# A change to a kernel

A Trainium2 kernel in raw Bass. Each change is traced through the code before it is run; then its result is given, and at the end why.

## The inputs

From the reference program:

~~~python
D_MODEL = 1024
BATCH = 1
SEQ = 512
DEPTH = 2
N_A = DEPTH // 2
N_B = DEPTH - N_A
POOL_WINDOWS = (2, 4, 8, 16)
POOL_GROUP = D_MODEL // len(POOL_WINDOWS)
N_HEADS = 16
HEAD_DIM = 64
N_KV_GROUPS = 4
HEADS_PER_GROUP = N_HEADS // N_KV_GROUPS
CMP_STRIDE = 16
CMP_LEN = 2 * CMP_STRIDE
CMP_HIDDEN = 128
SLC_BLOCK = 64
N_SELECT = 16
WINDOW = 512
Q_BLOCK = 64
N_BRANCH = 3
ROPE_THETA = 500000.0
ROT_DIM = HEAD_DIM // 4
D_FF = 2816
CONV_W = 3
PLE_DIM = 256
EPS = 1e-6
NEG = -1e30
FORCE_SCORE = 1e4
N_Q_HEADS = 8
N_KV_HEADS = 2
GROUP = N_Q_HEADS // N_KV_HEADS
WINDOW_2 = 128
ATTN_BLOCK = WINDOW_2
Q_WIDTH = N_Q_HEADS * HEAD_DIM
KV_WIDTH = N_KV_HEADS * HEAD_DIM
NUM_BUCKETS = 32
MAX_DISTANCE = 128
CONV_CHANNELS = D_MODEL // 2
CONV_WIDTH = 31
EVEN_IN = Q_WIDTH + 2 * KV_WIDTH + 2 * CONV_CHANNELS
EVEN_CAT = Q_WIDTH + CONV_CHANNELS
LRU_WIDTH = D_MODEL
LRU_HEADS = 8
LRU_BLOCK = LRU_WIDTH // LRU_HEADS
LRU_CONV_WIDTH = 4
RG_LRU_C = 8.0
RMS_EPS = 1e-6
LN_EPS = 1e-5
def setup_inputs(seed=0):
    out = dict(first_inputs(seed))
    for name, value in second_inputs(seed + 1).items():
        if name != "x":
            out[name + "_2"] = value
    return out
def setup_inputs(seed=0):
    import zlib
    import numpy as np
    out = dict(_drawn_inputs(seed))
    spreads = {}
    factors = {'norm_kv': 4.431,
     'cmp_pos_k': 8.0,
     'ffn_conv_b': 2.669,
     'norm_ple': 5.079,
     'norm_ffn1_2': 4.685,
     'norm_mix_2': 3.375,
     'norm_ffn2_2': 5.568,
     'attn_sinks_2': 27.675,
     'conv_ln_g_2': 22.066,
     'conv_ln_b_2': 22.727,
     'gate_a_b_2': 47.764,
     'gate_x_b_2': 31.503,
     'norm_final_2': 22.041,
     'conv_b_b_2': 8.0,
     'lru_conv_b_2': 4.387,
     'rel_bias_2': 3.17}
    for name, (base, spread) in spreads.items():
        noise = np.random.default_rng([zlib.crc32(name.encode()), seed]).standard_normal(out[name].shape)
        drawn = base * np.exp(spread * noise) if base else spread * noise
        out[name] = jnp.asarray(drawn.astype(out[name].dtype))
    for name, factor in factors.items():
        out[name] = (out[name] * factor).astype(out[name].dtype)
    return out
~~~

## The kernel

This version passes the check below. Parts that the changes do not touch are left out, as marked.

~~~python
from contextlib import ExitStack
import concourse.bass as bass
import numpy as np
from concourse import mybir
F32 = mybir.dt.float32
F32R = mybir.dt.float32r
BF16 = mybir.dt.bfloat16
I32 = mybir.dt.int32
ALU = mybir.AluOpType
ACT = mybir.ActivationFunctionType
AX = mybir.AxisListType.X
P = 128
T = 512
NT = T // P
D = 1024
ND = D // P
DFF = 2816
NF = DFF // P
HALF_F = NF // 2
SLOT = 16
# ... lines 21 to 23 left out
HD = 64
QK_SCALE = HD ** -0.5
# ... lines 26 to 28 left out
CS = 16
NCMP = T // CS - 1
NC = 32
TAPS = 31
PAD = 3
CC = 4
# ... lines 35 to 49 left out
VC, _at = {}, 0
for _name, _n in VEC_LIST:
    VC[_name] = _at
    _at += _n
NVEC = _at
# ... lines 55 to 64 left out
J0, TILES, SEGS_BEFORE = {}, [], [0]
for _name, _jobs, _tiles, _segs in STAGES:
    J0[_name] = len(TILES)
# ... lines 68 to 76 left out
PREP_OF = {n: i for i, n in enumerate(PREPS)}
H_COUNT = {}
_at = 0
for _name in PREPS:
    H_COUNT[_name] = _at
    if _name in GAIN:
        _at += ND
ACC_READS = {"pool": 0, "up": 44, "down": 0, "ple": 16, "kproj": 8, "vproj": 4, "gates": 2, "qproj": 8, "wout": 0,
             "ein": 12, "einv": 5, "rec": 8, "lgate": 0, "ogate": 8}
FREE0, _at = {}, 4
for _name, _, _, _ in STAGES:
    FREE0[_name] = _at
    _at += ACC_READS[_name.rstrip("0123456789")]
STAGE_ORDER = []
# ... lines 91 to 97 left out
NEXT_PREP = {"pool": "up0", "down0": "ple0", "ple0": "kv", "wout0": "up1", "down1": "ple1", "ple1": "final1",
             "final1": "up2", "down2": "mixe", "wout1": "up3", "down3": "up4", "down4": "mixo", "wout2": "up5",
             "down5": "final2"}
BAND = P + CS
# ... lines 102 to 115 stand in the diff
    return sum(NT - kb for kb in USES[x]) * P
def use_at(x, kb):
    return sum(NT - k for k in USES[x] if k < kb) * P
# ... lines 119 to 121 left out
def x_before(prep):
    return ND * PREP_OF[prep]
# ... lines 124 to 133 left out
def build(nc, a, stop_after=None):
    with ExitStack() as ctx:
        def sb(name, shape, dt=F32, to=ctx):
            return to.enter_context(nc.sbuf_tensor(name, shape, dt))
        def sem(name):
            return ctx.enter_context(nc.semaphore(name))
        x = sb("x", [P, ND, T])
        with ExitStack() as part:
# ... lines 142 to 147 stand in the diff
        w_hi = [sb(f"w_hi{s}", [P, SLOT * P], F32R) for s in range(2)]
        w_lo = [sb(f"w_lo{s}", [P, SLOT * P], F32R) for s in range(2)]
        vec = sb("vec", [P, NVEC])
        rs = sb("rs", [P, T])
        sq_sum = sb("sq_sum", [P, T])
# ... lines 153 to 155 left out
        sq = sb("sq", [P, T])
        silu_g = sb("silu_g", [P, T])
        hid = sb("hid", [P, 2, T])
        ones = sb("ones", [P, P])
        ident = sb("ident", [P, P])
        eps = sb("eps", [P, 2])
# ... lines 162 to 176 left out
        with ExitStack() as part:
# ... lines 178 to 207 left out
            with ExitStack() as sub:
                rcos = sb("rcos", [P, T], to=sub)
                rsin = sb("rsin", [P, T], to=sub)
# ... lines 211 to 231 stand in the diff
            rc = sb("rc", [P, ND, T], to=part)
            ra = sb("ra", [P, ND, T], to=part)
# ... lines 234 to 238 left out
        bank = [ctx.enter_context(nc.psum_tensor(f"bank{i}", [P, T], F32)) for i in range(8)]
        STAT, CONV_A, CONV_G, MISC, LN = 4, 5, 6, 7, 7
# ... lines 241 to 245 left out
        w_hi_done, w_lo_done = sem("w_hi_done"), sem("w_lo_done")
        const_set = sem("const_set")
        ident_set = sem("ident_set")
        seg_done = sem("seg_done")
        acc_free = sem("acc_free")
        x_ready = sem("x_ready")
        h_hi_done, h_lo_done = sem("h_hi_done"), sem("h_lo_done")
# ... lines 253 to 268 left out
        rs_turned, rs_col_done = sem("rs_turned"), sem("rs_col_done")
# ... lines 270 to 281 left out
        qk_done, max_done, nmax_done, exp_done = sem("qk_done"), sem("max_done"), sem("nmax_done"), sem("exp_done")
        fac_done, scaled, scaled_a, turned = sem("fac_done"), sem("scaled"), sem("scaled_a"), sem("turned")
        kept_v, kept_a, pv_done = sem("kept_v"), sem("kept_a"), sem("pv_done")
# ... lines 285 to 291 stand in the diff
        lam_vec, lam_act, lgate_done, g_sig, lru_act, lru_vec, lru_pool = (
# ... lines 293 to 298 stand in the diff
        enabled = STAGE_ORDER if stop_after is None else STAGE_ORDER[:STAGE_ORDER.index(stop_after) + 1]
        n_jobs = max([J0[s] + JOBS_OF[s] for s in enabled if s in J0])
# ... lines 301 to 304 left out
        def _(sp):
# ... lines 306 to 309 left out
            sp.dma_start(vec[:], a["vec"]).then_inc(vec_loaded, 16)
            def load(stage, q, u):
                j = J0[stage] + u
                n = TILES[j] * P
                if j >= 1:
                    sp.wait_ge(w_lo_done, J0[stage] + q - 1)
# ... lines 316 to 373 left out
        def _(pe):
            def three(out, wh, wl, mh, ml, first, final):
                pe.matmul(out, wh, mh, start=first, stop=False)
                pe.matmul(out, wh, ml, start=False, stop=False)
                return pe.matmul(out, wl, mh, start=False, stop=final)
            def tile_of(slot, n):
                return w_hi[slot][:, n * P:(n + 1) * P], w_lo[slot][:, n * P:(n + 1) * P]
# ... lines 381 to 439 left out
            def dense(stage, q, hi, lo, ready, base, residual=None, after=None, chunks=ND, banks=4):
                j = J0[stage] + q
                pe.wait_ge(w_lo_done, j + 1)
                for g in range(2):
                    n = 2 * q + g
                    if residual is None:
                        pe.wait_ge(acc_free, FREE0[stage] + n + 1 - banks)
                    elif n >= 4:
                        pe.wait_ge(x_ready, x_before(residual) + n - 3)
                    for k in range(ND):
                        if n == 0 and k < chunks:
                            pe.wait_ge(ready, base + k + 1)
                        mm = three(bank[n % banks][:], *tile_of(j % 2, g * ND + k), hi[:, k], lo[:, k], k == 0, k == ND - 1)
                    mm.then_inc(seg_done, 1)
                    if after is not None:
                        after(n)
# ... lines 456 to 598 left out
                def qk(u, i):
                    s, b, g = unit(u)
                    t = T_ORDER[i]
                    n, cols = (t + 1) * P, slice(t * P, (t + 1) * P)
                    if u == 0 and i == 0:
                        pe.wait_ge(k_done, 8)
                        pe.wait_ge(k_hi_done, 16)
                        pe.wait_ge(k_lo_done, 8)
                        pe.wait_ge(cs_vec, NT)
                        pe.wait_ge(acc_free, FREE0["qproj"] + 8)
                    if b == 0 and i == 0:
                        pe.wait_ge(q_lo_done, s + 1)
                    if u >= 1:
                        pe.wait_ge(u_exp, 4 * (u - 1) + i + 1)
                    out = bank[t][:, 0:n]
                    pe.matmul(out, oq[:, s, cols], kst[:, b, g, 0, 0:n], start=True, stop=False)
                    pe.matmul(out, oq[:, s, cols], kst[:, b, g, 1, 0:n], start=False, stop=False)
                    pe.matmul(bank[t][:, cols], mask_bf[:, 0], mask_bf[:, 1], start=False, stop=True).then_inc(u_qk, 1)
                def turn(u, x):
                    n = 3 * u + x
                    if x == 0:
                        pe.wait_ge(u_scaled, NT * (u + 1))
                    if n >= 2:
                        pe.wait_ge(u_lo, n - 1)
                    else:
                        pe.wait_ge(cs_lo, n + 3)
                    for kb in USES[x]:
                        for t in range(kb, NT):
                            at, to = t * (t + 1) // 2 * P + kb * P, use_at(x, kb) + (t - kb) * P
                            mm = pe.transpose(bank[4 + n % 2][:, to:to + P], probs[u % 3][:, at:at + P], ident[:])
                    mm.then_inc(u_turned, 1)
                def pv(u, x):
                    s, b, g = unit(u)
                    n, out = 3 * u + x, bank[6 + s % 2]
                    if b == 0 and x == 0 and s >= 2:
                        pe.wait_ge(o_sum, s - 1)
                    if n == 0:
                        pe.wait_ge(acc_free, FREE0["vproj"] + NT)
                    pe.wait_ge(u_lo, n + 1)
                    for kb in USES[x]:
                        at = n % SLOTS * T + use_at(x, kb)
                        wide = slice(at, at + (NT - kb) * P)
                        pe.matmul(out[:, kb * P:T], vst[:, kb, b, g], p_hi_ring[:, wide], start=b == 0 and kb == 0, stop=False)
                        mm = pe.matmul(out[:, kb * P:T], vst[:, kb, b, g], p_lo_ring[:, wide], start=False, stop=False)
                    mm.then_inc(u_pv, 1)
# ... lines 644 to 676 left out
            def even():
# ... lines 678 to 683 left out
                pe.wait_ge(w_lo_done, j + 1)
                pe.wait_ge(acc_free, FREE0["einv"] - 3)
                for k in range(ND):
                    mm = three(bank[0][:], *tile_of(j % 2, k), h_hi[:, k], h_lo[:, k], k == 0, k == ND - 1)
                mm.then_inc(seg_done, 1)
                for t in range(NT):
                    pe.wait_ge(acc_free, FREE0["einv"] + t - 2)
                    cols = slice(t * P, (t + 1) * P)
# ... lines 692 to 695 left out
                    mm.then_inc(seg_done, 1)
                pe.wait_ge(diag_vec, 1)
                turn_rs(PREP_OF["mixe"] + 1)
                pe.wait_ge(diag_in, 16)
                for i in range(4):
                    if i >= 2:
# ... lines 702 to 753 stand in the diff
                          after=lambda n: stats("mixo") if n == 0 else None)
                def lru_gates(c):
                    j = J0["lgate"]
# ... lines 757 to 767 left out
                pe.wait_ge(w_lo_done, J0["lgate"] + 1)
# ... lines 769 to 771 left out
            for stage in enabled:
# ... lines 773 to 788 left out
                elif stage == "rec":
                    odd()
                elif stage == "final2":
                    stats("final2")
                elif stage == "wout0":
# ... lines 794 to 802 stand in the diff
                        dense(stage, q, r_hi, r_lo, y_lo, 0, residual="up5")
        @block.scalar
        def _(act):
            def split_w(j, count=None, segs=None):
                if j >= n_jobs:
                    return
                act.wait_ge(w_loaded[j % 2], 16 * (j // 2 + 1) if count is None else count)
                if j >= 2:
                    act.wait_ge(seg_done, SEGS_BEFORE[j - 1] if segs is None else segs)
                n = TILES[j] * P
                act.activation(w_hi[j % 2][:, 0:n], w_raw[j % 2][:, 0:n], ACT.Copy).then_inc(w_hi_done, 1)
            def wait_apart(s, count):
                act.wait_ge(s, count)
                if not isinstance(count, int):
                    act.wait_ge(const_set, 3)
            def root(prep):
                n = PREP_OF[prep]
                act.wait_ge(stat_done, n + 1)
                act.activation(rs[:], bank[STAT][:], ACT.Sqrt, bias=eps[:, 0:1], scale=1.0 / D).then_inc(root_done, 1)
# ... lines 822 to 1014 left out
            def attention():
# ... lines 1016 to 1042 left out
                for u in range(UNITS + 6):
# ... lines 1044 to 1061 left out
                    if u == 1:
# ... lines 1063 to 1068 left out
                        for r in range(4):
                            rows = slice(32 * r, 32 * (r + 1))
                            src = vcm[rows, r % 2::2].unsqueeze(2).broadcast_to([32, 2, 2, HD])
                            to = vcw[rows, r::4, 0:HD].rearrange("p (i j) d -> p i j d", i=2)
                            act.activation(to, src, ACT.Copy).then_inc(vc_hi_done, 1)
            def residual(stage):
# ... lines 1075 to 1079 left out
            def even():
                for c in range(6):
                    split_w(J0["ein"] + c + 1)
                    if c == 0:
                        root("mixe")
# ... lines 1085 to 1134 stand in the diff
                                .then_inc(ln_act, 1)
                        for c in range(CC):
                            act.wait_ge(ln_act, 2 + c)
                            act.activation(e_hi[:, CC + c], cy[:, c], ACT.Copy).then_inc(ln_hi, 1)
            def odd():
                act.wait_ge(lam_vec, 1)
                act.activation(lt[:, 1], lt[:, 0], ACT.Exp, scale=-1.0).then_inc(lam_act, 1)
                for q in range(4):
# ... lines 1143 to 1145 left out
                    for g in range(2):
                        c = 2 * q + g
                        act.wait_ge(acc_free, FREE0["rec"] + c + 1)
                        act.activation(rc[:, c], taps_in[:, g, PAD:], ACT.Identity, bias=col("lru_b", c),
                                       scale=col("lru_w", 3 * ND + c)).then_inc(r_seed, 1)
                        act.wait_ge(r_tap, 3 * c + 3)
                        act.activation(r_hi[:, c], rc[:, c], ACT.Copy).then_inc(rc_hi, 1)
# ... lines 1153 to 1218 left out
        def _(dve):
# ... lines 1220 to 1597 left out
            def add_halves(s):
                c, half = s // 2, s % 2
                if half == 0 and c >= 2:
                    dve.wait_ge(o_lo_done, c - 1)
# ... lines 1602 to 1604 left out
            def residual(stage):
                nxt = NEXT_PREP[stage]
                for q in range(4):
                    split_w(J0[stage] + q + 1)
                    for m in (2 * q, 2 * q + 1):
                        dve.wait_ge(seg_done, SEG0[stage] + m + 1)
                        add_to_x(nxt, m, bank[m % 4][:], 1.0)
                        split_x(nxt, m)
            def final(prep, gain, done, base):
                norm_factors(prep)
                for m in range(ND):
                    dve.scalar_tensor_tensor(out=x[:, m], in0=x[:, m], scalar=col(gain, m), in1=rs[:], op0=ALU.mult,
# ... lines 1617 to 1637 stand in the diff
                    if q == 0:
                        norm_factors("mixe")
                    for n in (2 * q, 2 * q + 1):
                        dve.wait_ge(seg_done, SEG0["ein"] + n + 1)
                        c = n // 2
                        to = eq[:, n - 8] if n >= 8 else hid[:, c % 2] if n % 2 == 0 else taps_in[:, c % 2, PAD:]
                        dve.tensor_tensor(to, bank[n % 4][:], rs[:], ALU.mult).then_inc(acc_free, 1)
                    if q < 4:
# ... lines 1646 to 1732 stand in the diff
                                .then_inc(ln_lo, 1)
            def odd():
                lam = vec[:, VC["lam"]:VC["lam"] + ND]
                count = 0
                def step(ins):
                    nonlocal count
                    ins.then_inc(lam_vec, 1)
                    count += 1
                    dve.wait_ge(lam_vec, count)
# ... lines 1742 to 1844 left out
        def _(pool):
# ... lines 1846 to 1890 left out
            def attention():
# ... lines 1892 to 1894 left out
                for u in range(UNITS + 6):
                    if 1 <= u <= UNITS:
                        s, b, g = unit(u - 1)
                        st = stat4[:, (u - 1) % 2]
# ... lines 1899 to 1901 left out
                        pool.tensor_tensor(st[:, 3], st[:, 2], gates[:, :, (1 + b) * NH + s], ALU.mult).then_inc(u_fac, 1)
                        pool.wait_ge(u_fac, u)
                        for t in T_ORDER:
                            at, n = t * (t + 1) // 2 * P, (t + 1) * P
                            e = probs[(u - 1) % 3][:, at:at + n]
                            pool.tensor_scalar(e, e, st[:, 3, t:t + 1], 1.0, ALU.mult, ALU.mult).then_inc(u_scaled, 1)
                    if u >= 9 and u % 4 == 1:
                        out_lo((u - 9) // 4)
# ... lines 1910 to 1939 stand in the diff
                    for c in range(ND):
                        if k == 0:
# ... lines 1942 to 1947 left out
            for stage in enabled:
# ... lines 1949 to 1952 left out
                elif stage == "kproj":
                    rope_cos()
# ... lines 1955 to 1961 stand in the diff
                    squares(NEXT_PREP[stage])
def constants():
    c, freq = np.zeros((P, 3 * P), np.float32), np.zeros(P, np.float32)
    c[:, 0:P] = np.eye(P)
    half = HD // 8
# ... lines 1967 to 1974 left out
def pool_bands():
    since = np.arange(BAND)[None, :] - np.arange(P)[:, None]
    out = np.zeros((2, len(POOL_WINDOWS), P, BAND), np.float32)
    for g, w in enumerate(POOL_WINDOWS):
        inside = (since >= 0) & (since < w)
        count = np.minimum(np.arange(BAND) + 1, w).astype(np.float32)
# ... lines 1981 to 1985 left out
    end = CS * np.arange(NC) + 2 * CS - 1
# ... lines 1987 to 2023 left out
    cols = lambda v: np.asarray(v).reshape(-1, P).T
# ... lines 2025 to 2063 left out
    glu = np.stack([ga, gb], 1).transpose(0, 2, 1, 3, 4).reshape(4, P, SLOT * P)
# ... lines 2065 to 2099 left out
~~~

## The check

Each version is built for the chip and then run in the instruction-level simulator with its race detector on. The run must end, and the outputs must be finite and agree with the reference within bounds. A version can fail by a data race, a semaphore race, a deadlock, NaN or inf, wrong values, a read of memory that it has not written, or a refusal by the build. The simulator fills memory that was never written with NaN and refuses most reads of bytes that still belong to an earlier tile.

## Change 1, to the kernel above

~~~diff
--- before.py
+++ after.py
@@ -102,14 +102,14 @@
 HALF_POOL = SLOT * P // 2
 ROPE_FREE = [FREE0["kproj"] + 5 + _r for _r in range(4)] + [None] + [FREE0["qproj"] + 1 + _r for _r in range(8)]
 CS_SHIFTED, CS_DONE = NT + 2 * 2 + 1, NT + 2 * 7 + 1
-UNIT_ORDER_PE = (("qk", 0), ("turn", 0), ("qk", 1), ("pv", 3), ("turn", 1), ("qk", 2), ("pv", 0), ("turn", 2),
-                 ("pv", 1), ("qk", 3), ("turn", 3), ("pv", 2))
 T_ORDER = (0, 2, 3, 1)
 USES = ((0,), (1,), (2, 3))
 SLOTS = 4
 CS_BANKS = (2, 3, 4, 7)
 E_UNITS = 8
-LN_AT = (5, 7)
+E_SPANS = (4 * P, 3 * P)
+PE_TAPS = 21
+TAPS_AT, TAPS_EACH, LN_AT = 0, 5, (6, 8)
 UNITS = 2 * NH
 LAM_STEPS = 18
 def use_span(x):
@@ -142,6 +142,7 @@
             kst = sb("kst", [P, 2, NG, 2, T], F32R, to=part)
         with ExitStack() as part:
             eprobs = [sb(f"eprobs{i}", [P, NT, 2 * P], to=part) for i in range(3)]
+            eturned = [sb(f"eturned{i}", [P, 7 * P], to=part) for i in range(3)]
         h_hi = sb("h_hi", [P, ND, T], F32R)
         h_lo = sb("h_lo", [P, ND, T], F32R)
         w_raw = [sb(f"w_raw{s}", [P, SLOT * P]) for s in range(2)]
@@ -211,21 +212,27 @@
             o_f = [sb(f"o_f{i}", [P, T], to=part) for i in range(2)]
         with ExitStack() as part:
             e_hi = sb("e_hi", [P, ND, T], F32R, to=part)
-            e_lo = sb("e_lo", [P, ND, T], F32R, to=part)
-            eq = sb("eq", [P, 5, T], to=part)
-            ev = sb("ev", [P, NT, P], to=part)
-            e_rs = sb("e_rs", [P, NT], to=part)
-            ebias = sb("ebias", [P, 8, 2 * P], to=part)
-            glu = sb("glu", [P, CC, TAPS - 1 + T], to=part)
-            cy = sb("cy", [P, CC, T], to=part)
-            estat = sb("estat", [P, 2, 4, NT], to=part)
-            sinks = sb("sinks", [P, 8], to=part)
             with ExitStack() as sub:
+                ebias = sb("ebias", [P, 8, 2 * P], to=sub)
                 relb = sb("relb", [32, 8], to=sub)
                 onehot = sb("onehot", [32, BLOCK_F + 1], to=sub)
                 outside = sb("outside", [8, BLOCK_F + 1], to=sub)
                 diag = sb("diag", [8, BLOCK_F + 1], to=sub)
                 flip = sb("flip", [P, P], to=sub)
+            e_lo = sb("e_lo", [P, ND, T], F32R, to=part)
+            eq = sb("eq", [P, 4, T], to=part)
+            kz = sb("kz", [P, 2, T], to=part)
+            vz = sb("vz", [P, 2, NT, P], to=part)
+            e_rs = sb("e_rs", [P, NT], to=part)
+            glu = sb("glu", [P, CC, TAPS - 1 + T], to=part)
+            cy = sb("cy", [P, CC, T], to=part)
+            tap_diag = sb("tap_diag", [P, PE_TAPS, P], to=part)
+            eb_hi = sb("eb_hi", [P, 8, 2 * P], F32R, to=part)
+            eb_lo = sb("eb_lo", [P, 8, 2 * P], F32R, to=part)
+            ident_r = sb("ident_r", [P, P], F32R, to=part)
+            estat = sb("estat", [P, 2, 4, NT], to=part)
+            sinks = sb("sinks", [P, 8], to=part)
+            nsinks = sb("nsinks", [P, 8], to=part)
         with ExitStack() as part:
             r_hi = sb("r_hi", [P, ND, T], F32R, to=part)
             r_lo = sb("r_lo", [P, ND, T], F32R, to=part)
@@ -285,7 +292,9 @@
         o_hi_done, o_lo_done = sem("o_hi_done"), sem("o_lo_done")
         e_loaded, diag_mm, diag_vec, diag_out, diag_in, flipped, bias_kept = (
             sem(n) for n in ("e_loaded", "diag_mm", "diag_vec", "diag_out", "diag_in", "flipped", "bias_kept"))
-        glu_sig, glu_done, y_seed, y_tap, y_tap_p = (sem(n) for n in ("glu_sig", "glu_done", "y_seed", "y_tap", "y_tap_p"))
+        glu_sig, glu_done, y_seed, y_tap, y_made = (sem(n) for n in ("glu_sig", "glu_done", "y_seed", "y_tap", "y_made"))
+        bias_hi, ident_kept, taps_made, zeroed = sem("bias_hi"), sem("ident_kept"), sem("taps_made"), sem("zeroed")
+        k_kept, v_kept, sinks_neg = sem("k_kept"), sem("v_kept"), sem("sinks_neg")
         ln_add, ln_mm, ln_vec, ln_sq, ln_act, ln_hi, ln_lo = (
             sem(n) for n in ("ln_add", "ln_mm", "ln_vec", "ln_sq", "ln_act", "ln_hi", "ln_lo"))
         u_done, r_seed, r_tap, rc_hi, rc_lo = (sem(n) for n in ("u_done", "r_seed", "r_tap", "rc_hi", "rc_lo"))
@@ -293,6 +302,7 @@
             sem(n) for n in ("lam_vec", "lam_act", "lgate_done", "g_sig", "lru_act", "lru_vec", "lru_pool"))
         gel_done, y_done, y_hi, y_lo, e_norm, glu_zero = (sem(n) for n in ("gel_done", "y_done", "y_hi", "y_lo", "e_norm", "glu_zero"))
         out_ready, stored = sem("out_ready"), sem("stored")
+        squares_of = (hid[:, 0], hid[:, 1], sq[:], silu_g[:])
         def col(name, m):
             at = VC[name] + m
             return vec[:, at:at + 1] if isinstance(at, int) else vec[:, bass.ds(at, 1)]
@@ -702,52 +712,108 @@
                         pe.wait_ge(bias_kept, i - 1)
                     pe.matmul(bank[5 + i % 2][:], flip[:], ebias[:, 2 * i:2 * i + 2].rearrange("p h s -> p (h s)"),
                               start=True, stop=True).then_inc(flipped, 1)
-                pe.wait_ge(acc_free, FREE0["einv"] + 5)
                 def qk(u, t):
                     r, half = u // 2, u % 2
-                    rows = slice(half * HD, (half + 1) * HD)
                     lo, n = (0, P) if t == 0 else ((t - 1) * P, 2 * P)
+                    cols = slice(2 * P - n, 2 * P)
+                    if u == 0 and t == 0:
+                        pe.wait_ge(bias_kept, 4)
+                        pe.wait_ge(ident_kept, 1)
+                        pe.wait_ge(k_kept, 2)
+                        pe.wait_ge(v_kept, NT)
+                        pe.wait_ge(zeroed, 2)
                     if u >= 1:
-                        pe.wait_ge(scaled, 4 * (u - 1) + t + 1)
-                    pe.matmul(bank[t][:, 0:n], eq[rows, r, t * P:(t + 1) * P], eq[rows, 4, lo:lo + n],
-                              start=True, stop=True).then_inc(qk_done, 1)
-                def turn(u, t):
-                    n = 4 * u + t
-                    pe.wait_ge(e_norm, n + 1)
-                    if n >= 2:
-                        pe.wait_ge(kept_a, n - 1)
-                    for b in range(0 if t else 1, 2):
-                        mm = pe.transpose(bank[4 + t % 2][:, b * P:(b + 1) * P], eprobs[u % 3][:, t, b * P:(b + 1) * P],
-                                          ident[:])
+                        pe.wait_ge(exp_done, 5 * (u - 1) + t + 1)
+                    out = bank[t][:, 0:n]
+                    pe.matmul(out, ident_r[:], eb_hi[:, u, cols], start=True, stop=False)
+                    pe.matmul(out, ident_r[:], eb_lo[:, u, cols], start=False, stop=False)
+                    pe.matmul(out, eq[:, r, t * P:(t + 1) * P], kz[:, half, lo:lo + n], start=False, stop=True).then_inc(qk_done, 1)
+                def turn(u, x):
+                    if x == 0:
+                        pe.wait_ge(e_norm, 4 * (u + 1))
+                    if u >= 1:
+                        pe.wait_ge(kept_a, 2 * (u - 1) + x + 1)
+                    for kb in (2 * x, 2 * x + 1):
+                        for t in range(kb, min(kb + 2, NT)):
+                            to, at = (kb % 2 * 2 + t - kb) * P, P if t == kb else 0
+                            mm = pe.transpose(bank[4 + x][:, to:to + P], eprobs[u % 3][:, t, at:at + P], ident[:])
                     mm.then_inc(turned, 1)
-                def pv(u, t):
+                def pv(u, x):
                     r, half = u // 2, u % 2
-                    out = bank[6][half * HD:(half + 1) * HD, t * P:(t + 1) * P]
-                    if half == 0 and t == 0 and r:
+                    if half == 0 and x == 0 and r:
                         pe.wait_ge(o_lo_done, ND + r)
-                    pe.wait_ge(kept_a, 4 * u + t + 1)
-                    for b in range(0 if t else 1, 2):
-                        mm = pe.matmul(out, ev[:, t - 1 + b, half * HD:(half + 1) * HD],
-                                       hid[:, t % 2, b * P:(b + 1) * P], start=(b == 0 or t == 0), stop=b == 1)
+                    pe.wait_ge(kept_a, 2 * u + x + 1)
+                    for kb in (2 * x, 2 * x + 1):
+                        n, at = min(2, NT - kb) * P, x * 4 * P + kb % 2 * 2 * P
+                        mm = pe.matmul(bank[6][:, kb * P:kb * P + n], vz[:, half, kb], eturned[u % 3][:, at:at + n],
+                                       start=half == 0 and kb == 0, stop=half == 1 and kb == NT - 1, skip_group_check=True)
                     mm.then_inc(pv_done, 1)
+                def taps(first, last):
+                    for tap in range(first, min(last, PE_TAPS)):
+                        if tap == 0:
+                            pe.wait_ge(taps_made, 1)
+                            pe.wait_ge(glu_zero, 1)
+                            pe.wait_ge(glu_done, CC)
+                            pe.wait_ge(rs_col_done, 2)
+                        mm = pe.matmul(bank[MISC][:], tap_diag[:, tap], glu[:, CC - 1, tap:tap + T], start=tap == 0,
+                                       stop=tap == PE_TAPS - 1)
+                        if tap == PE_TAPS - 1:
+                            mm.then_inc(y_made, 1)
+                def layer_sums(i):
+                    if i == 0:
+                        pe.wait_ge(y_tap, 3 * (TAPS - 1) + TAPS - PE_TAPS)
+                    else:
+                        pe.wait_ge(ln_vec, CC)
+                    for c in range(CC):
+                        if i:
+                            pe.wait_ge(ln_sq, c + 1)
+                        mm = pe.matmul(bank[LN][:], ones[:], (cy[:, c], squares_of[c])[i], start=c == 0, stop=c == CC - 1)
+                    mm.then_inc(ln_mm, 1)
+                made = 0
                 for u in range(E_UNITS + 3):
-                    now, back = u < E_UNITS, 2 <= u < E_UNITS + 2
-                    for part, t in UNIT_ORDER_PE:
-                        if part == "qk" and now:
-                            qk(u, t)
-                        elif part == "turn" and back:
-                            turn(u - 2, t)
-                        elif part == "pv" and t == 3 and u >= 3:
-                            pv(u - 3, t)
-                        elif part == "pv" and t < 3 and back:
-                            pv(u - 2, t)
+                    now, back, last = u < E_UNITS, 2 <= u < E_UNITS + 2, u >= 3
+                    if now:
+                        qk(u, 0)
+                        qk(u, 1)
+                    if back:
+                        turn(u - 2, 0)
+                    if last:
+                        pv(u - 3, 0)
+                    if u >= TAPS_AT:
+                        taps(made, made + TAPS_EACH // 2)
+                        made += TAPS_EACH // 2
+                    if now:
+                        qk(u, 2)
+                        qk(u, 3)
+                    if back:
+                        turn(u - 2, 1)
+                    if last:
+                        pv(u - 3, 1)
+                    if u >= TAPS_AT:
+                        taps(made, made + TAPS_EACH - TAPS_EACH // 2)
+                        made += TAPS_EACH - TAPS_EACH // 2
                     if u in LN_AT:
-                        i = LN_AT.index(u)
-                        pe.wait_ge(ln_add, 4 * i + 4)
-                        if i:
-                            pe.wait_ge(ln_vec, CC)
-                        pe.matmul(bank[LN][:], ones[:], sq[:] if i == 0 else sq_sum[:], start=True, stop=True)\
-                            .then_inc(ln_mm, 1)
+                        layer_sums(LN_AT.index(u))
+            def even_output():
+                stage = "wout1"
+                for pair in range(2):
+                    for part, chunks in enumerate((range(CC, ND), range(CC))):
+                        for n in range(4 * pair, 4 * pair + 4):
+                            j = J0[stage] + n // 2
+                            if part == 0:
+                                pe.wait_ge(w_lo_done, j + 1)
+                                if pair:
+                                    pe.wait_ge(x_ready, x_before("up3") + n - 3)
+                            for k in chunks:
+                                if pair == 0 and n == 0:
+                                    if part == 0:
+                                        pe.wait_ge(ln_lo, k - CC + 1)
+                                    else:
+                                        pe.wait_ge(o_lo_done, ND + k + 1)
+                                mm = three(bank[n % 4][:], *tile_of(j % 2, n % 2 * ND + k), e_hi[:, k], e_lo[:, k],
+                                           part == 0 and k == CC, part == 1 and k == CC - 1)
+                            if part:
+                                mm.then_inc(seg_done, 1)
             def odd():
                 for q in range(4):
                     dense("rec", q, h_hi, h_lo, h_lo_done, H_COUNT["mixo"],
@@ -794,9 +860,7 @@
                     for q in range(4):
                         dense(stage, q, o_hi, o_lo, o_lo_done, 0, residual="up1")
                 elif stage == "wout1":
-                    pe.wait_ge(ln_lo, 4)
-                    for q in range(4):
-                        dense(stage, q, e_hi, e_lo, o_lo_done, ND, residual="up3", chunks=4)
+                    even_output()
                 elif stage == "wout2":
                     pe.wait_ge(acc_free, FREE0["ogate"] + ND)
                     for q in range(4):
@@ -1085,50 +1149,55 @@
                     if c < 4:
                         act.wait_ge(acc_free, FREE0["ein"] + 2 * c + 2)
                         act.activation(taps_in[:, c % 2, PAD:], taps_in[:, c % 2, PAD:], ACT.Sigmoid).then_inc(glu_sig, 1)
-                        act.wait_ge(glu_done, c + 1)
-                        act.activation(cy[:, c], glu[:, c, TAPS - 1:], ACT.Identity, bias=col("cb_b", c),
-                                       scale=col("cb_w", (TAPS - 1) * CC + c)).then_inc(y_seed, 1)
+                    if 1 <= c < 4:
+                        act.wait_ge(glu_done, c)
+                        act.activation(cy[:, c - 1], glu[:, c - 1, TAPS - 1:], ACT.Identity, bias=col("cb_b", c - 1),
+                                       scale=col("cb_w", (TAPS - 1) * CC + c - 1)).then_inc(y_seed, 1)
+                act.activation(ident_r[:], ident[:], ACT.Copy).then_inc(ident_kept, 1)
                 split_w(J0["wout1"])
+                for i in range(4):
+                    act.wait_ge(flipped, i + 1)
+                    act.activation(eb_hi[:, 2 * i:2 * i + 2].rearrange("p h s -> p (h s)"), bank[5 + i % 2][:], ACT.Copy,
+                                   scale=1.0 / QK_SCALE).then_inc(bias_hi, 1)
                 def exps(u):
                     st = estat[:, u % 2]
                     act.wait_ge(nmax_done, u + 1)
+                    if u >= 3:
+                        act.wait_ge(turned, 2 * (u - 2))
                     for t in range(NT):
-                        cols = slice(P if t == 0 else 0, 2 * P)
-                        e = eprobs[u % 3][:, t, cols]
-                        act.activation(e, e, ACT.Exp, bias=st[:, 1, t:t + 1], accum_out=st[:, 2, t:t + 1])\
-                            .then_inc(exp_done, 1)
+                        n = P if t == 0 else 2 * P
+                        act.activation(eprobs[u % 3][:, t, 2 * P - n:], bank[t][:, 0:n], ACT.Exp, bias=st[:, 1, t:t + 1],
+                                       scale=QK_SCALE, accum_out=st[:, 2, t:t + 1]).then_inc(exp_done, 1)
                     act.activation(st[:, 0], st[:, 1], ACT.Exp, bias=sinks[:, u:u + 1]).then_inc(exp_done, 1)
-                def keep(u, t):
-                    n = 4 * u + t
-                    act.wait_ge(turned, n + 1)
-                    if n >= 2:
-                        act.wait_ge(pv_done, n - 1)
-                    cols = slice(P if t == 0 else 0, 2 * P)
-                    act.activation(hid[:, t % 2, cols], bank[4 + t % 2][:, cols], ACT.Copy).then_inc(kept_a, 1)
-                for u in range(E_UNITS + 3):
-                    if u == LN_AT[1] + 1:
-                        act.wait_ge(ln_mm, 2)
-                        act.activation(silu_g[:], bank[LN][:], ACT.Sqrt, bias=eps[:, 1:2], scale=1.0 / (CC * P))\
-                            .then_inc(ln_act, 1)
-                    if 2 <= u < E_UNITS + 2:
-                        for t in (0, 1):
-                            keep(u - 2, t)
-                    if u >= 4 and u % 2 == 0:
-                        r = (u - 4) // 2
-                        act.wait_ge(pv_done, 8 * (r + 1))
+                def keep(u, x):
+                    act.wait_ge(turned, 2 * u + x + 1)
+                    if u >= 3:
+                        act.wait_ge(pv_done, 2 * (u - 3) + x + 1)
+                    at, n = x * 4 * P, E_SPANS[x]
+                    act.activation(eturned[u % 3][:, at:at + n], bank[4 + x][:, 0:n], ACT.Copy).then_inc(kept_a, 1)
+                for u in range(E_UNITS + 4):
+                    now, back = u < E_UNITS, 2 <= u < E_UNITS + 2
+                    if back:
+                        keep(u - 2, 0)
+                    if u >= 5 and u % 2 == 1:
+                        r = (u - 5) // 2
+                        act.wait_ge(pv_done, 4 * (r + 1))
                         act.activation(e_hi[:, r], bank[6][:], ACT.Copy).then_inc(o_hi_done, 1)
-                    if 2 <= u < E_UNITS + 2:
-                        for t in (2, 3):
-                            keep(u - 2, t)
-                    if u < E_UNITS:
+                    if back:
+                        keep(u - 2, 1)
+                    if now:
                         exps(u)
+                    if u == LN_AT[0] - 2:
+                        act.wait_ge(y_made, 1)
+                        act.activation(cy[:, CC - 1], bank[MISC][:], ACT.Identity, bias=col("cb_b", CC - 1)).then_inc(y_seed, 1)
                     if u == LN_AT[0] + 1:
                         for c in range(CC):
                             act.wait_ge(ln_vec, c + 1)
-                            if c >= 1:
-                                act.wait_ge(ln_add, 4 + c)
-                            act.activation(sq[:], cy[:, c], ACT.Square).then_inc(ln_sq, 1)
-                    if u == LN_AT[1] + 2:
+                            act.activation(squares_of[c], cy[:, c], ACT.Square).then_inc(ln_sq, 1)
+                    if u == LN_AT[1]:
+                        act.wait_ge(ln_mm, 2)
+                        act.activation(rs[:], bank[LN][:], ACT.Sqrt, bias=eps[:, 1:2], scale=1.0 / (CC * P)).then_inc(ln_act, 1)
+                    if u == LN_AT[1] + 1:
                         for c in range(CC):
                             act.wait_ge(ln_vec, CC + 2 + c)
                             act.activation(cy[:, c], cy[:, c], ACT.Silu, bias=col("ln_b", c), scale=col("ln_g", c))\
@@ -1617,21 +1686,23 @@
                                              op1=ALU.mult).then_inc(done, 1)
                     dve.wait_ge(done, base + m + 1)
             def even():
-                todo = [(1, tap) for tap in range(TAPS - 1)] + [(c, tap) for tap in range(TAPS - 1) for c in (2, 3)]
-                taps_made = 0
-                def conv_taps(count):
-                    nonlocal taps_made
-                    for i in range(taps_made, min(taps_made + count, len(todo))):
-                        c, tap = todo[i]
-                        if tap == 0:
+                todo = [(0, tap) for tap in range(TAPS - 1)]
+                todo += [(c, tap) for tap in range(TAPS - 1) for c in (1, 2)] + [(CC - 1, tap) for tap in range(PE_TAPS, TAPS)]
+                place = {step: i for i, step in enumerate(todo)}
+                tapped_now = 0
+                def conv_taps(count, end=3 * (TAPS - 1)):
+                    nonlocal tapped_now
+                    count = min(count, end - tapped_now)
+                    for c, tap in todo[tapped_now:tapped_now + count]:
+                        if (c, tap - 1) in place:
+                            dve.wait_ge(y_tap, place[c, tap - 1] + 1)
+                        else:
                             dve.wait_ge(glu_zero, 1)
                             dve.wait_ge(glu_done, c + 1)
                             dve.wait_ge(y_seed, c + 1)
-                        else:
-                            dve.wait_ge(y_tap, i - 1 if c > 1 else i)
                         dve.scalar_tensor_tensor(out=cy[:, c], in0=glu[:, c, tap:tap + T], scalar=col("cb_w", tap * CC + c),
                                                  in1=cy[:, c], op0=ALU.mult, op1=ALU.add).then_inc(y_tap, 1)
-                    taps_made += count
+                    tapped_now += count
                 dve.memset(glu[:, :, 0:TAPS - 1], 0.0).then_inc(glu_zero, 1)
                 for q in range(6):
                     split_w(J0["ein"] + q + 1)
@@ -1646,87 +1717,85 @@
                         dve.wait_ge(glu_sig, q + 1)
                         dve.tensor_tensor(glu[:, q, TAPS - 1:], hid[:, q % 2], taps_in[:, q % 2, PAD:], ALU.mult)\
                             .then_inc(glu_done, 1)
-                    if q >= 2:
+                    if q >= 1:
                         conv_taps(8)
                 dve.wait_ge(diag_mm, 1)
                 dve.tensor_tensor(diag[:], bank[MISC][0:8, 0:BLOCK_F + 1], outside[:], ALU.add).then_inc(diag_vec, 1)
+                dve.wait_ge(e_loaded, 16 * 5)
+                dve.tensor_scalar(nsinks[:], sinks[:], -1.0, None, ALU.mult).then_inc(sinks_neg, 1)
+                dve.wait_ge(zeroed, 1)
                 dve.wait_ge(seg_done, SEG0["einv"] + 1)
-                dve.tensor_tensor(eq[:, 4], bank[0][:], rs[:], ALU.mult).then_inc(acc_free, 1)
-                conv_taps(10)
+                for half in range(2):
+                    rows = slice(half * HD, (half + 1) * HD)
+                    dve.tensor_tensor(kz[rows, half], bank[0][rows], rs[rows], ALU.mult).then_inc(k_kept, 1)
+                dve.wait_ge(k_kept, 2)
+                dve.sem_inc(acc_free, 1)
+                conv_taps(8)
                 dve.wait_ge(rs_turned, 2)
                 dve.tensor_copy(e_rs[:], bank[MISC][:].rearrange("p (t q) -> p t q", t=NT)[:, :, 0]).then_inc(rs_col_done, 1)
                 dve.wait_ge(rs_col_done, 2)
+                dve.wait_ge(zeroed, 2)
                 for t in range(NT):
                     dve.wait_ge(seg_done, SEG0["einv"] + t + 2)
-                    dve.tensor_scalar(ev[:, t], bank[(t + 1) % 4][:, 0:P], e_rs[:, t:t + 1], None, ALU.mult)\
-                        .then_inc(acc_free, 1)
+                    for half in range(2):
+                        cols = slice(half * HD, (half + 1) * HD)
+                        ins = dve.tensor_scalar(vz[:, half, t, cols], bank[(t + 1) % 4][:, cols], e_rs[:, t:t + 1], None, ALU.mult)
+                    ins.then_inc(v_kept, 1)
                 for i in range(4):
-                    dve.wait_ge(flipped, i + 1)
-                    dve.tensor_copy(ebias[:, 2 * i:2 * i + 2].rearrange("p h s -> p (h s)"), bank[5 + i % 2][:])\
-                        .then_inc(bias_kept, 1)
+                    dve.wait_ge(bias_hi, i + 1)
+                    pair = slice(2 * i, 2 * i + 2)
+                    dve.scalar_tensor_tensor(out=eb_lo[:, pair].rearrange("p h s -> p (h s)"), in0=bank[5 + i % 2][:],
+                                             scalar=1.0 / QK_SCALE, in1=eb_hi[:, pair].rearrange("p h s -> p (h s)").bitcast(F32),
+                                             op0=ALU.mult, op1=ALU.subtract).then_inc(bias_kept, 1)
                     conv_taps(1)
-                dve.wait_ge(bias_kept, 4)
                 split_w(J0["wout1"])
-                def bias(u, t):
-                    cols = slice(P if t == 0 else 0, 2 * P)
-                    if u >= 3 and t == 0:
-                        dve.wait_ge(turned, 4 * (u - 2))
-                    dve.wait_ge(qk_done, 4 * u + t + 1)
-                    dve.scalar_tensor_tensor(out=eprobs[u % 3][:, t, cols], in0=bank[t][:, 0:P if t == 0 else 2 * P],
-                                             scalar=QK_SCALE, in1=ebias[:, u, cols], op0=ALU.mult, op1=ALU.add)\
-                        .then_inc(scaled, 1)
-                def maxima(u):
+                def maxima(u, ts):
                     st = estat[:, u % 2]
-                    for t in range(NT):
-                        cols = slice(P if t == 0 else 0, 2 * P)
-                        dve.wait_ge(scaled, 4 * u + t + 1)
-                        dve.tensor_reduce(st[:, 0, t:t + 1], eprobs[u % 3][:, t, cols], AX, ALU.max).then_inc(max_done, 1)
-                    dve.wait_ge(max_done, 4 * u + 4)
-                    dve.tensor_scalar(st[:, 1], st[:, 0], sinks[:, u:u + 1], -1.0, ALU.max, ALU.mult).then_inc(nmax_done, 1)
-                def factor(u, k):
+                    for t in ts:
+                        dve.wait_ge(qk_done, 4 * u + t + 1)
+                        dve.tensor_reduce(st[:, 0, t:t + 1], bank[t][:, 0:P if t == 0 else 2 * P], AX, ALU.max, negate=True)\
+                            .then_inc(max_done, 1)
+                    if NT - 1 in ts:
+                        dve.wait_ge(max_done, 4 * u + 4)
+                        dve.wait_ge(sinks_neg, 1)
+                        dve.tensor_scalar(st[:, 1], st[:, 0], QK_SCALE, nsinks[:, u:u + 1], ALU.mult, ALU.min).then_inc(nmax_done, 1)
+                def factor(u):
                     st = estat[:, u % 2]
-                    if k == 0:
-                        dve.wait_ge(exp_done, 5 * (u + 1))
-                        dve.tensor_tensor(st[:, 2], st[:, 2], st[:, 0], ALU.add).then_inc(fac_done, 1)
-                    else:
-                        dve.wait_ge(fac_done, 2 * u + 1)
-                        dve.reciprocal(st[:, 3], st[:, 2]).then_inc(fac_done, 1)
-                def scale(u, t):
-                    dve.wait_ge(fac_done, 2 * u + 2)
-                    e = eprobs[u % 3][:, t, P if t == 0 else 0:]
-                    dve.tensor_scalar(e, e, estat[:, u % 2, 3, t:t + 1], None, ALU.mult).then_inc(e_norm, 1)
+                    dve.wait_ge(exp_done, 5 * (u + 1))
+                    if u >= 2:
+                        dve.wait_ge(e_norm, 4 * (u - 1))
+                    dve.tensor_tensor(st[:, 2], st[:, 2], st[:, 0], ALU.add).then_inc(fac_done, 1)
+                    dve.wait_ge(fac_done, 2 * u + 1)
+                    dve.reciprocal(st[:, 3], st[:, 2]).then_inc(fac_done, 1)
                 def keep_o(r):
                     dve.wait_ge(o_hi_done, ND + r + 1)
                     dve.tensor_tensor(e_lo[:, r], bank[6][:], e_hi[:, r].bitcast(F32), ALU.subtract)\
                         .then_inc(o_lo_done, 1)
-                for u in range(E_UNITS + 3):
-                    now, back = u < E_UNITS, 1 <= u <= E_UNITS
-                    if u == LN_AT[0] + 1:
+                for u in range(E_UNITS + 4):
+                    now = u < E_UNITS
+                    if now:
+                        maxima(u, (0, 1))
+                    conv_taps(4, len(todo) if u >= LN_AT[0] - 1 else 3 * (TAPS - 1))
+                    if u >= 5 and u % 2 == 1:
+                        keep_o((u - 5) // 2)
+                    if now:
+                        maxima(u, (2, 3))
+                    conv_taps(4, len(todo) if u >= LN_AT[0] - 1 else 3 * (TAPS - 1))
+                    if now:
+                        factor(u)
+                    if u == LN_AT[0]:
+                        conv_taps(len(todo), len(todo))
                         dve.wait_ge(ln_mm, 1)
                         for c in range(CC):
                             dve.scalar_tensor_tensor(out=cy[:, c], in0=bank[LN][:], scalar=-1.0 / (CC * P), in1=cy[:, c],
                                                      op0=ALU.mult, op1=ALU.add).then_inc(ln_vec, 1)
-                    if back:
-                        factor(u - 1, 0)
-                        factor(u - 1, 1)
-                    for t in range(NT):
-                        if now:
-                            bias(u, t)
-                        if back:
-                            scale(u - 1, t)
-                        if t == 1 and u >= 4 and u % 2 == 0:
-                            keep_o((u - 4) // 2)
-                    if now:
-                        maxima(u)
-                    if u <= LN_AT[0]:
-                        conv_taps(8)
-                    if u == LN_AT[1] + 1:
+                    if u == LN_AT[1]:
                         dve.wait_ge(ln_act, 1)
-                        dve.reciprocal(silu_g[:], silu_g[:]).then_inc(ln_vec, 1)
+                        dve.reciprocal(rs[:], rs[:]).then_inc(ln_vec, 1)
                         dve.wait_ge(ln_vec, CC + 1)
                         for c in range(CC):
-                            dve.tensor_tensor(cy[:, c], cy[:, c], silu_g[:], ALU.mult).then_inc(ln_vec, 1)
-                    if u == LN_AT[1] + 3:
+                            dve.tensor_tensor(cy[:, c], cy[:, c], rs[:], ALU.mult).then_inc(ln_vec, 1)
+                    if u == LN_AT[1] + 1:
                         for c in range(CC):
                             dve.wait_ge(ln_hi, c + 1)
                             dve.tensor_tensor(e_lo[:, CC + c], cy[:, c], e_hi[:, CC + c].bitcast(F32), ALU.subtract)\
@@ -1910,30 +1979,19 @@
             def out_lo(c):
                 pool.wait_ge(o_hi_done, c + 1)
                 pool.tensor_tensor(o_lo[:, c], o_f[c % 2][:], o_hi[:, c].bitcast(F32), ALU.subtract).then_inc(o_lo_done, 1)
-            def convolution_branch():
-                pool.wait_ge(glu_zero, 1)
-                pool.wait_ge(glu_done, 1)
-                pool.wait_ge(y_seed, 1)
-                for tap in range(TAPS - 1):
-                    if tap:
-                        pool.wait_ge(y_tap_p, 2 * tap)
-                    pool.tensor_scalar(sq[:], glu[:, 0, tap:tap + T], col("cb_w", tap * CC), None, ALU.mult)\
-                        .then_inc(y_tap_p, 1)
-                    pool.wait_ge(y_tap_p, 2 * tap + 1)
-                    pool.tensor_tensor(cy[:, 0], cy[:, 0], sq[:], ALU.add).then_inc(y_tap_p, 1)
-                pool.wait_ge(y_tap_p, 2 * (TAPS - 1))
-                pool.wait_ge(y_tap, 3 * (TAPS - 1))
-                pool.tensor_copy(sq[:], cy[:, 0]).then_inc(ln_add, 1)
-                for c in range(1, CC):
-                    pool.wait_ge(ln_add, c)
-                    pool.tensor_tensor(sq[:], sq[:], cy[:, c], ALU.add).then_inc(ln_add, 1)
-                for c in range(CC):
-                    pool.wait_ge(ln_sq, c + 1)
-                    if c == 0:
-                        pool.tensor_copy(sq_sum[:], sq[:]).then_inc(ln_add, 1)
-                    else:
-                        pool.wait_ge(ln_add, 4 + c)
-                        pool.tensor_tensor(sq_sum[:], sq_sum[:], sq[:], ALU.add).then_inc(ln_add, 1)
+            def even():
+                pool.wait_ge(h_lo_done, H_COUNT["mixe"] + 1)
+                pool.memset(kz[:], 0.0).then_inc(zeroed, 1)
+                pool.memset(vz[:], 0.0).then_inc(zeroed, 1)
+                at = VC["cb_w"] + CC - 1
+                taps = vec[:, at:at + CC * (PE_TAPS - 1) + 1:CC].unsqueeze(2).broadcast_to([P, PE_TAPS, P])
+                pool.tensor_tensor(tap_diag[:], ident[:].unsqueeze(1).broadcast_to([P, PE_TAPS, P]), taps, ALU.mult)\
+                    .then_inc(taps_made, 1)
+                for u in range(E_UNITS):
+                    pool.wait_ge(fac_done, 2 * u + 2)
+                    for t in range(NT):
+                        e = eprobs[u % 3][:, t, P if t == 0 else 0:]
+                        pool.tensor_scalar(e, e, estat[:, u % 2, 3, t:t + 1], 1.0, ALU.mult, ALU.mult).then_inc(e_norm, 1)
                 pool.wait_ge(ln_mm, 2)
             def recurrence_inputs():
                 for k in range(2):
@@ -1955,7 +2013,7 @@
                 elif stage == "attn":
                     attention()
                 elif stage == "ein":
-                    convolution_branch()
+                    even()
                 elif stage == "rec":
                     recurrence_inputs()
                 elif stage in NEXT_PREP:
~~~

### Trace

1. The diff, in order.
- Constants: `UNIT_ORDER_PE` goes; `E_SPANS`, `PE_TAPS = 21` and `LN_AT = (6, 8)` arrive.
- SBUF: `eturned`, `kz`, `vz`, `tap_diag`, `eb_hi`, `eb_lo`, `ident_r` and `nsinks` are new. `ebias` moves under `e_lo`; `ev` and `eq[:, 4]` go.
- Semaphores: `y_made`, `bias_hi`, `ident_kept`, `taps_made`, `zeroed`, `k_kept`, `v_kept` and `sinks_neg` are new.
- PE: bias enters through `ident_r` matmuls, transposes are packed in banks 4 and 5, pv accumulates in bank 6, 21 taps use bank 7, and `wout1` has its own order.
- ACT: reads scores from PSUM, splits the bias, keeps `eturned`.
- DVE: builds `kz` and `vz`, takes maxima from PSUM, does the other taps.
- Pool: clears `kz` and `vz`, builds `tap_diag`, scales `eprobs`.

2. Do the `eprobs` and the new `eturned` tensors overlap live data? The part closes before `h_hi` is allocated, so they share its bytes. Three `eprobs` take 3 × 4096 = 12288 B and three `eturned` take 3 × 3584 = 10752 B, 23040 B against the 32768 B of `h_hi` plus `h_lo`. The first `exps` follows `nmax_done`, which follows `qk_done`, queued after the last einv matmul. Skill page PSUM states that matmuls complete in program order, so the h reads are over.

3. Does `ebias` under `e_lo` clash? Its last reader is the fourth flip matmul. `bias_kept` reaches 4 after `bias_hi` 4, hence after `flipped` 4, and qk(0,0) waits for it. `keep_o(0)` comes after pv. Ordered.

4. Who writes `kz` and `vz` first? Pool memsets give `zeroed` 1 and 2. DVE waits `zeroed` 1 before the K halves and 2 before the V halves. The other quadrants stay zero, so the full 128-row contraction gives one head. PE waits `k_kept` 2, `v_kept` 4, `zeroed` 2. All bytes are covered.

5. Does the packed pv accumulate correctly? For half 0, kb 0 has `start=True` on columns 0:256 and clears the bank's bits. kb 1 writes 128:384: 128:256 accumulates, 256:384 is overwritten. kb 2 writes 256:512, and kb 3 writes 384:512. Half 1 accumulates everywhere; its zero columns leave the first 64 rows unchanged. The next r waits `o_lo_done` ≥ ND + r, which is r calls of `keep_o`. The sums are right.

6. Does bank recycling hold? `exp_done` rises 5 per unit; qk(u,t) waits 5(u−1)+t+1, the exp of bank t of the preceding unit. For u = 1, t = 0 the value is 1; for u = 7, t = 3 it is 34. Maxima preceded each exp through `nmax_done`. `kept_a` counts 2 per unit and turn(1,0) waits 1, which frees bank 4. `E_SPANS` gives 4 blocks for x = 0 and 3 for x = 1, matching (2+2) and (2+1) transposes.

7. Do the taps and layer norm stall? DVE does 8 taps at each of q = 1..5, then 8 and 4: 52. Units 0 to 4 bring it to 90. PE does 5 taps a unit and reaches 21 in unit 4, so `y_made` arrives and ACT seeds channel 3 at u = 4. DVE then does the last ten; `layer_sums(0)` waits for 90 + 10 = 100, reached at u = 6. Bank 7 was read for `e_rs` before tap 0 through `rs_col_done` 2. No cycle here.

8. Are new operands legal? Pool works only on SBUF. Each DVE operation on scores or bias has one PSUM tensor input. Transposes are F32 into F32 banks. `ident_r` and `eb_hi` are both F32R. The growth in SBUF is considerable, about 20 KiB in this part, but lines that allocate other tensors and the length of `vec` are left out, so no total can be formed.

9. Does `acc_free` still match its table? The table prints `"einv": 5`, and the first hunk begins at line 102, below it, so the value stays. The removed lines made `eq[:, 4]` (+1) and four `ev` tiles (+4): five. The new lines make `dve.sem_inc(acc_free, 1)` for K, while the V loop ends in `ins.then_inc(v_kept, 1)`. That is one in total. The other added ACT, Pool and PE lines do not increment `acc_free`.

10. Do the einv waits themselves survive? `pe.wait_ge(acc_free, FREE0["einv"] + t - 2)` asks for −2, −1, 0, +1. Only t = 3 needs K's release, since it reuses bank 0. The old wait for `FREE0["einv"] + 5` is gone. This stage therefore passes, with `acc_free` at `FREE0["einv"] + 1`.

11. What happens in the next consumer? `FREE0` adds 5 for einv, so later bases are four above the real count. The intervening `wout1` adds 0 in the table and its PE code waits on `x_ready`. The body of up3 is left out, so its exact wait is unseen. The printed `dense("rec", ...)` waits `acc_free` ≥ `FREE0["rec"] + n + 1 - 4`. At n = 0 that is base − 3, and even with all later readers finished the count is base − 4. No rec tile can be produced until this wait passes, and its readers need rec tiles. ACT's `acc_free` wait of `FREE0["rec"] + c + 1` is likewise unreachable. The shortage is permanent and schedule-independent.

12. Could `wout1` stop earlier? Four partial groups occupy banks 0 to 3; chunks 4..7 wait `ln_lo` 1..4 and chunks 0..3 wait `o_lo_done` 9..12. Pair 1 at n = 4 waits for x update 1, the reader of bank 0. It finishes.

13. The packed accumulation, aliasing and tap ordering close. The certain fault is four missing increments of `acc_free` after the V tiles, met no later than the rec projection. SBUF space remains a smaller uncertainty. The forecast is a run in which PE waits for ever for the accumulator-free count and the other engines wait behind it.

Verdict before the run: it deadlocks (chance of passing: 4 in 100).

### Result

The version deadlocked.

~~~text
DeadlockException: Deadlock detected!
simulate(): machine quiescent with 7 timeline(s) still parked — deadlock:
  Core 0: DVE waits for ACT, ACT waits for PE, PE waits for DVE.
  The program has branches, so an instruction said to be still to come may never run.
  Core 0: DVE is stuck at I-14709 (Reciprocal, kernel.py:1299): root_done (Sem117) is 8 and must be >= 9. ACT I-11329 (Activation, kernel.py:885) would add 1, but ACT is stuck at it; 4 more instructions would add to it.
  Core 0: ACT is stuck at I-11329 (Activation, kernel.py:885): stat_done (Sem116) is 8 and must be >= 9. PE I-6571 (Matmult, kernel.py:396) would add 1, but comes 25 instructions after I-6538, where PE is stuck; 4 more instructions would add to it.
  Core 0: PE is stuck at I-6538 (EventSemaphore, just before kernel.py:386): acc_free (Sem110) is 203 and must be >= 204. DVE I-14712 (TensorTensor, kernel.py:1401) would add 1, but comes 2 instructions after I-14709, where DVE is stuck; 51 more instructions would add to it.
  Core 0: SP is stuck at I-16665 (FusedRegOps, just before kernel.py:326): w_lo_done (Sem106) is 159 and must be >= 160. DVE I-14720 (TensorTensor, kernel.py:1294) would add 1, but comes 7 instructions after I-14709, where DVE is stuck; 52 more instructions would add to it.
  Core 0: PL is stuck at I-16894 (FusedRegOps, just before kernel.py:1934): act_hi_done (Sem123) is 66 and must be >= 67. ACT I-11334 (Activation, kernel.py:945) would add 1, but comes 4 instructions after I-11329, where ACT is stuck; 17 more instructions would add to it.
~~~

## Trying a fix

Step 9 found it: `acc_free` ends at 202 + 1 = 203. Step 11's offset places the stop at up3: base 207, first tile needs 204. A repair must equate table and releases; `v_kept` already guards the V banks, so `"einv"` becomes 1.

~~~diff
--- before.py
+++ after.py
@@ -83,5 +83,5 @@
         _at += ND
 ACC_READS = {"pool": 0, "up": 44, "down": 0, "ple": 16, "kproj": 8, "vproj": 4, "gates": 2, "qproj": 8, "wout": 0,
-             "ein": 12, "einv": 5, "rec": 8, "lgate": 0, "ogate": 8}
+             "ein": 12, "einv": 1, "rec": 8, "lgate": 0, "ogate": 8}
 FREE0, _at = {}, 4
 for _name, _, _, _ in STAGES:
~~~

The bases of up3 and every later stage fall by four, so up3's first four waits ask for 200 to 203, and 203 is there. The waits inside einv keep their values. PE reuses the V banks only after `v_kept` reaches 4, so no bank loses its guard. No SBUF is added. What remains is a fault hidden behind the stop, in the later stages, such as reuse of the enlarged even part; that seems unlikely. Chance of passing: 85 in 100.

The patched version passed the check.

The run confirms that lowering `"einv"` to 1 cures the fault; it was not run on a chip. It adds no wait and gives up no part of the change. The other place is the V loop, with four `acc_free` increments after `v_kept`. The cause's 202 and the forecast's waits of 200 to 203 rest on left-out lines, the stage order and up3's body. Step 11 itself called up3's wait unseen.

## Why change 1 failed

The rule is the code's own count: each stage after `pool` must add to `acc_free` exactly what `ACC_READS` says, since `FREE0` sums it for all later stages. Before the change, the K tile and four V tiles gave the five of the table. A chip would hang too, since the Trainium skill's page on debugging hangs lists unsatisfiable semaphore waits as a cause.

The trace in hindsight. The forecast of a deadlock was right, and so was the cause. Step 9 decided it, and step 11 gave the shift of four.

Step 11 could not see up3's lines, which are left out, and proved the stall only at rec. The counts 203 and 204 fit up3 if the stages run in the order that `NEXT_PREP` and the table suggest, inside step 13's "no later than the rec projection".

Step 8's "about 20 KiB in this part" is only a rough figure. The tensors kept for the whole part add 35872 B (`kz`, `vz`, `tap_diag`, `eb_hi`, `eb_lo`, `ident_r`, `nsinks`) and lose 12288 B (`ebias`, `ev`, a fifth of `eq`): 23584 B, or 23.0 KiB. The growth of the peak also depends on `BLOCK_F`, which is left out: before the change the `sub` tensors were allocated after the rest of the part, and now they lie under `e_lo`.

The pass of the patched version settles the space doubt and step 12's "It finishes".

To carry over. When a change adds, drops or moves a stage's increments of a shared semaphore, recount the increments left against the table that sets later wait bases. The stage itself may pass and a later stage starve.
